# A change to a kernel

A Trainium2 kernel in raw Bass. Each change is traced through the code before it is run; then its result is given, and at the end why.

## The inputs

From the reference program:

~~~python
D_MODEL = 1024
BATCH = 1
SEQ = 512
DEPTH = 2
N_MIXERS = 2
HEAD_DIM = 64
A_Q_HEADS = 12
A_KV_HEADS = 4
A_GROUP = A_Q_HEADS // A_KV_HEADS
WINDOW = 128
BLOCK = 128
SPAN = BLOCK + 2 * WINDOW
B_HEADS = 12
GRID_W = 64
NB_ROWS_MAX = 8
NB_COLS = 16
MEM_HEADS = 4
MEM_LEN = 256
N_BUCKETS = 32
MAX_DISTANCE = 128
D_FF = -(-8 * D_MODEL // (3 * 256)) * 256
RMS_EPS = 1e-6
A_IN = (A_Q_HEADS + 2 * A_KV_HEADS + MEM_HEADS) * HEAD_DIM
B_IN = (3 * B_HEADS + MEM_HEADS) * HEAD_DIM
MIX_WIDTH = (A_Q_HEADS + MEM_HEADS) * HEAD_DIM
NEG = -1e30
DEPTH_2 = 1
CHUNK = 64
RWKV_HEAD_DIM = 64
RWKV_WIDTH = D_MODEL
RWKV_HEADS = RWKV_WIDTH // RWKV_HEAD_DIM
CONV_WIDTH = D_MODEL
CONV_KERNEL = 31
DECAY_LORA = D_MODEL // 16
A_LORA = D_MODEL // 16
V_LORA = D_MODEL // 32
G_LORA = D_MODEL // 8
D_FF_2 = -(-8 * D_MODEL // (3 * 256)) * 256
N_IN_COLS = 3 * RWKV_WIDTH + 2 * CONV_WIDTH + 2 * D_MODEL
LN_EPS = 1e-5
GN_EPS = 64e-5
_drawn_inputs = setup_inputs
def setup_inputs(seed=0):
    out = dict(first_inputs(seed))
    for name, value in second_inputs(seed + 1).items():
        if name != "x":
            out[name + "_2"] = value
    return out
def setup_inputs(seed=0):
    import zlib
    import numpy as np
    out = dict(_drawn_inputs(seed))
    spreads = {}
    factors = {'sink_a': 8.0,
     'post_ffn_norm_2': 3.04,
     'decay_w1_2': 3.373,
     'decay_w2_2': 3.676,
     'gn_w_2': 4.063,
     'gn_b_2': 48.262,
     'conv_b_2': 8.0,
     'conv_ln_b_2': 36.916,
     'conv_ln_w_2': 5.798}
    for name, (base, spread) in spreads.items():
        noise = np.random.default_rng([zlib.crc32(name.encode()), seed]).standard_normal(out[name].shape)
        drawn = base * np.exp(spread * noise) if base else spread * noise
        out[name] = __import__('jax').numpy.asarray(drawn.astype(out[name].dtype))
    for name, factor in factors.items():
        out[name] = (out[name] * factor).astype(out[name].dtype)
    return out
~~~

## The kernel

This version passes the check below. Parts that the changes do not touch are left out, as marked.

~~~python
import numpy as np
import concourse.bass as bass
from concourse import mybir
from contextlib import ExitStack
P = 128
D = 1024
KD = D // P
TOK = 512
NT = TOK // P
HD = 64
HEADS = 12
MEM = 256
# ... lines 13 to 15 left out
RH = D // HD
C = 64
NC = TOK // C
# ... lines 19 to 38 left out
    half = np.arange(P) // HD
# ... lines 40 to 42 left out
    half, exact = 16, 8
# ... lines 44 to 78 left out
M_STRICT, M_INCL, M_UP, M_LOW, M_EYE = 0, 1, 2, 3, 9
class Panel:
    def __init__(self, src, kc, scale=None, split=False):
        self.src, self.kc, self.scale, self.split = src, kc, scale, split
# ... lines 83 to 86 left out
def build(nc, t, out, scratch):
# ... lines 88 to 91 left out
    with ctx:
# ... lines 93 to 96 left out
        sg = Signals()
        base = 16512
        cursor = [base]
        def at(name, shape, offset, dt=f32):
            return nc.alloc_sbuf_tensor_at(name, shape, dt, offset=offset)
        def take(name, shape, dt=f32):
# ... lines 103 to 106 left out
        ident = take("ident", [P, P])
        head_ones = take("head_ones", [P, P])
        masks = take("masks", [P, 10, C])
# ... lines 110 to 120 left out
        decay_end = take("decay_end", [P, KD, NC])
# ... lines 122 to 129 left out
        x_off = cursor[0]
# ... lines 131 to 136 left out
        h_off = cursor[0]
# ... lines 138 to 141 left out
        big = cursor[0]
        unit = 16384
# ... lines 144 to 158 left out
        tok_out = at("tok_out", [P, 2, 8, HD], so + 6208 + 4608)
        rpb_raw = at("rpb_raw", [P, HEADS, 8, 32], so)
        mix_out = at("mix_out", [P, KD, TOK], big)
        mix_sq = at("mix_sq", [P, KD, TOK], big + unit)
        pre_sq = at("pre_sq", [P, KD, TOK], big + 2 * unit)
# ... lines 164 to 168 left out
        x_in = at("x_in", [P, NT, D], big)
        mem_in = at("mem_in", [P, 2, D], big + unit)
        vec_rows = at("vec_rows", [P, 4, P], big + unit + 8192)
        memT = at("memT", [P, KD, MEM], big + 2 * unit)
        mem_sq = at("mem_sq", [P, KD, MEM], big + 2 * unit + 8192)
        mem_t = at("mem_t", [P, KD, MEM], big + 3 * unit)
        u_r, u_k, u_v, u_w, u_kk, u_b = (at(f"u_{n}", [P, KD, TOK], big + i * unit)
# ... lines 176 to 192 stand in the diff
        g2 = at("g2", [P, D], o_mem)
        gate_t = [u_b[:, i, :] for i in range(2)]
        z_t = [z_stage[:, i, :] for i in range(2)]
        lora_t = [u_b[:, 4 + i, :] for i in range(2)]
        end = max(ro, ffo + 8192, so + 12288 + 3072 + 2048)
        assert end <= nc.sbuf_usable_end, (end, nc.sbuf_usable_end)
        ps = ctx.enter_context(nc.psum_tensor("ps", [P, 8, 512], f32))
# ... lines 200 to 206 left out
        def linear(name, version, per_group=1):
            l = Linear(name, version, per_group)
            linears.append(l)
# ... lines 210 to 286 left out
        def units(layer):
            lst = []
            for tile in range(8):
                for e in range(2):
                    for blk in range(NT):
# ... lines 292 to 295 left out
                            u["from"] = (e, qmT[:, tile - 6, :])
# ... lines 297 to 300 left out
                        elif layer == 0:
                            head = 2 * tile + e
                            par, i = (head // 3) % 2, (head // 6) * 3 + head % 3
# ... lines 304 to 313 left out
                        else:
# ... lines 315 to 317 left out
                            u["from"] = (e, qT[:, tile, :])
# ... lines 319 to 325 left out
                            for w in (blk, blk + 1):
                                w0 = max(0, 128 * w - 64)
                                n = min(TOK, 128 * w + 64) - w0
                                u["v"].append((w0 - s0, n, vtok[0:n, w, vc:vc + HD]))
                        lst.append(u)
# ... lines 331 to 337 left out
        V_FIRST = {"mv0": 0, "mv1": 2, "v0": 4, "v1": 6, "end": 12}
        block = ctx.enter_context(nc.Block())
        loaded_at, count = [], [0] * 4
        for p, pan in enumerate(panels):
            count[p % 4] += 32 if pan.split else 16
            loaded_at.append(count[p % 4])
# ... lines 344 to 358 stand in the diff
        def parts(kind, half, i, bank):
# ... lines 360 to 374 stand in the diff
            eng.wait_ge(bank_out[2 * (m % 4) + half], m // 4 + 1)
        def product_out(eng, kind, i):
            half_out(eng, kind, i, 0)
            half_out(eng, kind, i, 1)
        vec_loads = []
        i = 0
        while i < len(VECS):
            name = VECS[i]
            cnt = VECS.count(name)
            if name == "r_k_2":
                rows = t[name][0].rearrange("(c e) n -> c (e n)", e=2)
            else:
                a = t[name] if len(t[name].shape) == 2 else t[name][0]
                rows = a.rearrange("v (c p) -> (v c) p", p=P)
# ... lines 389 to 406 left out
        def scale_by_decay(dve, c):
# ... lines 408 to 414 left out
            nc.vector.tensor_tensor(u_k[:, c, :], u_k[:, c, :], inv, ALU.mult).then_inc(sg["k_tilde"], 1)
        @block.sync
        def _(sp):
# ... lines 418 to 420 left out
            for p, pan in enumerate(panels):
# ... lines 422 to 457 left out
                dst = raw[:, p % 4, 0:pan.kc, :]
                if pan.split:
                    sp.dma_start(dst[:, :, 0:64], pan.src[0]).then_inc(loaded[p % 4], 16)
                    sp.dma_start(dst[:, :, 64:128], pan.src[1]).then_inc(loaded[p % 4], 16)
                else:
                    sp.dma_start(dst, pan.src).then_inc(loaded[p % 4], 16)
# ... lines 464 to 470 left out
        def _(pool):
# ... lines 472 to 493 left out
            def attention(layer):
# ... lines 495 to 502 left out
                def widen(tile):
                    for e in range(2):
                        b, src = ul[8 * tile + 4 * e]["from"]
                        ins = nc.gpsimd.tensor_scalar(q_wide[:, e, tile, :], src, head_ones[:, 64 * b:64 * b + 1], None, ALU.mult)
                    ins.then_inc(sg["q_wide_ready"], 1)
# ... lines 508 to 543 left out
            def b_of(c):
                pool.wait_ge(sg["rk_ready"], c + 1)
                nc.gpsimd.tensor_tensor(u_b[:, c, :], u_b[:, c, :], u_kk[:, c, :], ALU.mult).then_inc(sg["b_ready"], 1)
# ... lines 547 to 553 left out
            for i in range(3 * KD):
                split_lo(L["z"].p0 + i + 2)
                freed(pool, L["z"].g0 + i)
                dst = scratch["z"][i] if i < 2 * KD else scratch["conv"][i - 2 * KD]
                pool.dma_start(dst, z_t[i % 2]).then_inc(sg[f"z_out{i % 2}"], 16)
# ... lines 559 to 564 left out
                for c in EXP_SLOTS.get(i - 1, ()):
                    b_tilde_of(c)
            split_lo(L["rwkv_out"].p0 + 2)
            for par in range(2):
                pool.wait_ge(sg[f"bonus_out{par}"], 16 * KD // 2)
            pool.wait_ge(sg["w_sig"], KD)
# ... lines 571 to 592 stand in the diff
            for par in range(2):
                pool.wait_ge(sg[f"z_out{par}"], 16 * 3 * KD // 2)
            for c in range(KD):
                pool.dma_start(u_kk[:, c, :], scratch["z"][c]).then_inc(sg["merge_in"], 16)
                pool.dma_start(u_w[:, c, :], scratch["z"][KD + c]).then_inc(sg["merge_in"], 16)
                pool.dma_start(u_b[:, c, :], scratch["conv"][c]).then_inc(sg["merge_in"], 16)
            pool.dma_start(x_res[:, :, :], scratch["x"]).then_inc(sg["x_in_again"], 16)
            for c in range(KD):
                split_lo(L["rwkv_out"].p0 + c + 2)
                pool.wait_ge(sg["z_sig"], 2 * (c + 1))
                nc.gpsimd.tensor_tensor(u_b[:, c, :], u_b[:, c, :], u_w[:, c, :], ALU.mult).then_inc(sg["conv_gated"], 1)
# ... lines 604 to 606 left out
            add_residual("out2", u_r)
# ... lines 608 to 610 left out
        def _(act):
# ... lines 612 to 614 left out
            def link(ins):
                own[0] += 1
                ins.then_inc(sg["act_own"], 1)
                act.wait_ge(sg["act_own"], own[0])
            def split_hi(upto):
                while nxt[0] < min(upto, len(panels)):
# ... lines 621 to 628 left out
                    nc.scalar.activation(w_hi[p % 2][:, 0:pan.kc, :], raw[:, p % 4, 0:pan.kc, :],
                                         ACT.Copy).then_inc(hi_done, 1)
# ... lines 631 to 643 left out
            def squares(src, dst, ready, count, width=TOK):
                for c in range(KD):
                    act.wait_ge(ready, count + c + 1)
                    nc.scalar.activation(dst[:, c, 0:width], src[:, c, 0:width], ACT.Square).then_inc(sg["sq_ready"], 1)
# ... lines 648 to 670 left out
            def prenorm_late(version, x_count, gain, name):
                act.wait_ge(used, last_reader[version - 1])
                for c in range(KD):
                    act.wait_ge(sg["x_new"], x_count + c + 1)
                    nc.scalar.activation(h_hi[:, c, :], x_res[:, c, :], ACT.Copy, scale=gain(c)).then_inc(hh, 1)
# ... lines 676 to 678 left out
            def evac_squares(name, dst, sq, permuted=False):
                for i, b in groups(name):
# ... lines 681 to 685 left out
                    nc.scalar.activation(d, src, ACT.Copy).then_inc(bank_free[b], 1)
# ... lines 687 to 698 left out
            def attention(layer):
                b0 = NU * layer
                ul = U[layer]
                def out_of(i):
# ... lines 703 to 707 left out
                    rows = [m for _, m, _ in u["v"]]
# ... lines 709 to 741 left out
            def values(name, width=TOK):
                def turned(c):
                    act.wait_ge(sg["v_turned"], V_FIRST[name] + c + 1)
                    bank, c0 = 4 + 2 * (c % 2), c * P
# ... lines 746 to 749 left out
                    else:
                        dst = vtok[:, 0:NT, c0:c0 + P] if name == "v0" else mv[:, int(name[2]), :, c0:c0 + P]
# ... lines 752 to 805 left out
            for i, b in groups("lora"):
                if i % 2:
                    nc.scalar.activation(lora_t[0], ps[:, b, :], ACT.Copy).then_inc(bank_free[b], 1)
                    act.wait_ge(sg["lora_sum"], i // 2 + 1)
                    if i == 1:
                        nc.scalar.activation(lora_wa[0:64, :], lora_t[1][0:64, :], ACT.Tanh)
                        nc.scalar.activation(lora_wa[64:P, :], lora_t[1][64:P, :], ACT.Copy).then_inc(sg["lora_ready"], 1)
# ... lines 813 to 849 left out
            def decay_of(c):
# ... lines 851 to 857 left out
                nc.scalar.activation(decay_end[:, c, :], cum[:, :, C - 1], ACT.Exp, scale=-DECAY).then_inc(sg["decay"], 1)
            def staged(i, b):
                if i >= 2:
                    act.wait_ge(sg[f"z_out{i % 2}"], 16 * (i // 2))
                nc.scalar.activation(z_t[i % 2], ps[:, b, :], ACT.Copy).then_inc(bank_free[b], 1)
            def beside(i):
                if i == 2:
                    mean()
                if i == 5:
                    for c in range(KD):
                        act.wait_ge(sg["conv_centered"], c + 1)
                        nc.scalar.activation(u_w[:, c, :], u_kk[:, c, :], ACT.Square).then_inc(sg["conv_sq"], 1)
# ... lines 870 to 882 left out
                for c in W_SLOTS.get(i, ()):
                    w_of(c)
                for c in EXP_SLOTS.get(i, ()):
                    decay_of(c)
            act.wait_ge(sg["x_out"], 16)
            for i, b in groups("z"):
                staged(i, b)
                beside(i)
            act.wait_ge(used, last_reader[8])
            high(9, u_w)
            for i, b in groups("conv_out"):
                staged(2 * KD + i, b)
                beside(2 * KD + i)
# ... lines 896 to 914 stand in the diff
                    nc.scalar.activation(u_k[:, c, :], u_r[:, c, :], ACT.Square).then_inc(sg["y_sq"], 1)
                if c >= 2 and c < KD + 2:
                    act.wait_ge(sg["y_sq_sums"], c - 1)
                    if c >= 4:
                        act.wait_ge(sg["y_rec"], c - 3)
                    nc.scalar.activation(head_stat[:, c % 2, 0, 0:8], ps[:, (6, 2)[c % 2], 0:8], ACT.Sqrt,
                                         scale=1.0 / HD, bias=eps[:, 2:3]).then_inc(sg["y_std"], 1)
            act.wait_ge(sg["merge_in"], 16 * 3 * KD)
            for c in range(KD):
                act.wait_ge(sg["t_ready"], n["t"] + c + 1)
                nc.scalar.activation(h_hi[:, c, :], u_r[:, c, :], ACT.Copy).then_inc(hh, 1)
                for gate in (u_kk, u_w):
# ... lines 927 to 936 left out
            for i in range(NT):
                act.wait_ge(sg["out_t"], i + 1)
                nc.scalar.activation(out_s[:, i, 0:512], ps[:, i, :], ACT.Copy).then_inc(sg["out_ready0"], 1)
        @block.vector
        def _(dve):
            n = {"rms": 0, "spread": 0, "hid": 0, "step": 0, "post": 0, "gate": 0, "pre": 0}
            own = [0]
            def link(ins):
                own[0] += 1
                ins.then_inc(sg["dve_own"], 1)
                dve.wait_ge(sg["dve_own"], own[0])
# ... lines 948 to 954 left out
            def sum_squares(sq):
                for c in range(KD - 1):
                    n["post"] += 1
                    dve.wait_ge(sg["post_sq"], n["post"])
                    if c:
                        dve.wait_ge(sg["sum_step"], n["step"])
                        nc.vector.tensor_tensor(sq[:, 0, :], sq[:, 0, :], sq[:, c, :], ALU.add).then_inc(sg["sum_step"], 1)
                        n["step"] += 1
                n["post"] += 1
            def low(version, src, gain=None, width=TOK):
                for c in range(KD):
                    dve.wait_ge(hh, KD * version + c + 1)
                    a, hi, lo = src[:, c, 0:width], h_hi[:, c, 0:width].bitcast(f32), h_lo[:, c, 0:width]
                    if gain:
                        nc.vector.scalar_tensor_tensor(lo, a, gain(c), hi, ALU.mult, ALU.subtract).then_inc(hl, 1)
                    else:
                        nc.vector.tensor_tensor(lo, a, hi, ALU.subtract).then_inc(hl, 1)
            def low_of_chunk(version, src, gain, c):
                dve.wait_ge(hh, KD * version + c + 1)
                nc.vector.scalar_tensor_tensor(h_lo[:, c, :], src[:, c, :], gain(c), h_hi[:, c, :].bitcast(f32),
                                               ALU.mult, ALU.subtract).then_inc(hl, 1)
            def sum_pre(c):
                n["pre"] += 1
                dve.wait_ge(sg["pre_sq"], n["pre"])
                if c:
# ... lines 980 to 982 left out
                    ins = nc.vector.tensor_tensor(o, pre_sq[:, c, :], a, ALU.add)
                    if c < KD - 1:
                        link(ins)
                    else:
                        ins.then_inc(sg["pre_sum"], 1)
            def residual(post, late=None):
# ... lines 989 to 993 left out
                for c in range(KD + 4):
                    if post and c < KD:
                        freed(dve, L[name].g0 + c)
                        nc.vector.scalar_tensor_tensor(src[:, c, :], src[:, c, :], gain(c), ps[:, 5, :],
                                                       ALU.mult, ALU.mult).then_inc(sg["post_scaled"], 1)
# ... lines 999 to 1086 left out
            for i, e in enumerate((EPS_RMS, EPS_LN, EPS_GN)):
                ins = nc.vector.memset(eps[:, i:i + 1], e)
# ... lines 1089 to 1172 left out
            for i in range(3 * KD):
# ... lines 1174 to 1177 left out
                nc.vector.scalar_tensor_tensor(u[:, c, 1:TOK], ps[:, g % 4, 0:TOK - 1], vec("mu_rkv_2", c, which),
                                               u[:, c, 1:TOK], ALU.mult, ALU.add).then_inc(bank_free[g % 4], 1)
                conv(6)
            conv(len(conv_steps))
            def add_up(src, ready):
                acc = ps[:, 6, :]
                for c in range(1, KD):
# ... lines 1185 to 1187 left out
                    ins = nc.vector.tensor_tensor(o, src[:, c, :], a, ALU.add)
                    if c < KD - 1:
                        link(ins)
                ins.then_inc(sg["conv_sum"], 1)
# ... lines 1192 to 1222 left out
            def bonus_of(c):
# ... lines 1224 to 1226 left out
                nc.vector.tensor_tensor(tmp_flat[4 + c % 2], u_v[:, c, :], ps[:, 7, :], ALU.mult).then_inc(sg["bonus_v"], 1)
# ... lines 1228 to 1240 left out
            for i in (0, 2):
                ins = nc.vector.memset(tmp[i][:, :, 0:1], 1.0)
            ins.then_inc(sg["temps_free"], 1)
            dve.wait_ge(sg["starts_loaded"], 16)
            for c in range(KD + 2):
                if c < KD:
                    dve.wait_ge(sg["w_sig"], c + 1)
                    nc.vector.tensor_tensor_scan(u_w[:, c, :], starts[:, :], u_w[:, c, :], 0.0, ALU.mult, ALU.add
                                                 ).then_inc(sg["cum_ready"], 1)
                if c >= 2:
                    scale_by_decay(dve, c - 2)
            for par in range(2):
# ... lines 1253 to 1302 stand in the diff
                    dve.wait_ge(sg["y_sums"], c + 1)
                    nc.vector.scalar_tensor_tensor(u_r[:, c, :], ps[:, 4 + c % 2, :], -1.0 / HD, u_r[:, c, :], ALU.mult,
                                                   ALU.add).then_inc(sg["y_centered"], 1)
                if 2 <= c < KD + 2:
                    k = c - 2
                    dve.wait_ge(sg["y_std"], k + 1)
# ... lines 1309 to 1311 left out
                if c >= 4:
                    k = c - 4
                    y = u_r[:, k, :]
                    dve.wait_ge(sg["y_spread"], k + 1)
                    nc.vector.scalar_tensor_tensor(y, y, vec("gn_w_2", k), ps[:, (3, 7)[k % 2], :], ALU.mult, ALU.mult
# ... lines 1317 to 1322 left out
                    nc.vector.tensor_tensor(y, y, ps[:, k % 2, :], ALU.mult).then_inc(sg["t_ready"], 1)
            low(10, u_r)
            for c in range(KD):
# ... lines 1326 to 1332 left out
                nc.vector.tensor_tensor(u_kk[:, c, :], u_kk[:, c, :], u_b[:, c, :], ALU.add).then_inc(sg["t_ready"], 1)
# ... lines 1334 to 1340 left out
        def _(pe):
            n = {"sum": 0, "hid": 0, "post": 0, "t": 0, "copies": 0, "sq": 0, "step": 0, "out": 0, "pre": 0}
            def chunk_sums(src, first, last, blocks=NT):
                for j in range(blocks):
                    ins = nc.tensor.matmul(ps[:, 4, j:j + 1], src[:, j * P:(j + 1) * P], ones_col[:, 0:1],
                                           start=(first and j == 0), stop=(last and j == blocks - 1))
                if last:
                    n["sum"] += 1
                    ins.then_inc(sg["sums_done"], 1)
# ... lines 1350 to 1380 left out
            def project(name, width=TOK, between=None):
                l = L[name]
                for i in range(l.groups):
# ... lines 1384 to 1386 left out
                    for q in range(l.per_group):
# ... lines 1388 to 1392 left out
                        for k in range(pan.kc):
# ... lines 1394 to 1404 left out
                            first, end = q == 0 and k == 0, q == l.per_group - 1 and k == pan.kc - 1
# ... lines 1406 to 1474 left out
            def values(name, width=TOK):
                l = L[name]
                def turn(c):
# ... lines 1478 to 1482 left out
                    bank = 4 + 2 * (c % 2)
# ... lines 1484 to 1596 left out
            def beside(i):
# ... lines 1598 to 1617 left out
                for c in W_SLOTS.get(i, ()):
                    pre_w(c)
            project("z", between={i: (lambda i=i: beside(i)) for i in range(2 * KD)})
            project("conv_out", between={i: (lambda i=i: beside(2 * KD + i)) for i in range(KD)})
            pe.wait_ge(*reader[0])
# ... lines 1623 to 1629 stand in the diff
                for half in range(2):
                    bank = banks[half]
                    if m >= 4:
# ... lines 1633 to 1720 stand in the diff
            pe.wait_ge(sg["g2_loaded"], 16)
            def gate(c):
                nc.tensor.matmul(ps[:, c % 2, :], g2[:, c * P:(c + 1) * P], lora_g[:, :], start=True, stop=True
                                 ).then_inc(sg["gate_done"], 1)
            for c in range(KD + 3):
                if c < KD:
                    if c >= 2:
                        pe.wait_ge(sg["y_centered"], c - 1)
                    nc.tensor.matmul(ps[:, 4 + c % 2, :], head_ones[:, :], u_r[:, c, :], start=True, stop=True
                                     ).then_inc(sg["y_sums"], 1)
                if 2 <= c < KD + 2:
# ... lines 1732 to 1735 left out
                    for j in range(NT):
                        last = nc.tensor.matmul(ps[:, (6, 2)[k % 2], 2 * j:2 * j + 2], u_k[:, k, j * P:(j + 1) * P], head_ones[:, 0:P:HD],
# ... lines 1738 to 1774 left out
def kernel(**inputs):
# ... lines 1776 to 1792 left out
    for name, shape in (("tvec", (HEADS, 16, 512)), ("rpb_rows", (16, 8 * (HEADS * 8 * 31 + 16) + 16)), ("x", (P, KD, TOK)), ("z", (2 * KD, P, TOK)),
                        ("conv", (KD, P, TOK)), ("bonus", (KD, P, TOK))):
        scratch[name] = nc.dram_tensor("scratch_" + name, shape, f32, kind="Internal").ap()
# ... lines 1796 to 1799 left out
~~~

## The check

Each version is built for the chip and then run in the instruction-level simulator with its race detector on. The run must end, and the outputs must be finite and agree with the reference within bounds. A version can fail by a data race, a semaphore race, a deadlock, NaN or inf, wrong values, a read of memory that it has not written, or a refusal by the build. The simulator fills memory that was never written with NaN and refuses most reads of bytes that still belong to an earlier tile. The race detector takes semaphore waits and drains, with what follows from them, as order. Queue order serves between TensorE's matmuls and transposes, except in the row-tile case below; on another engine it does not order a compute instruction's write after an earlier compute instruction's read, whatever the distance. It also counts as data races, when nothing orders them, two engines on one PSUM bank and 32-partition quadrant, reads included; two matmuls from different row tiles of one tiling mode into one bank and quadrant; and two Pool instructions in which different Q7 cores both read or both write the same 16 partitions, the cores being counted from each operand's start partition. A wait on an engine's compute instruction covers its earlier compute instructions. Most reads of SBUF or PSUM bytes last written under another tensor's name are refused, padding included.

## Change 1, to the kernel above

~~~diff
--- before.py
+++ after.py
@@ -176,17 +176,13 @@
                                          for i, n in enumerate(("r", "k", "v", "w", "kk", "b")))
         ro = big + 6 * unit
         wk = {}
-        o = h_off
-        for n, shape in (("lab_eye", [P, RH, 2 * C]), ("triT", [P, RH, 2 * C]), ("lak", [P, 2, RH, C]),
-                         ("mrbk", [P, 2, RH, C])):
+        for n, shape, o in (("lab_eye", [P, RH, C], h_off), ("triT", [P, 2, RH, C], h_off + 4096),
+                            ("tri", [P, RH, C], h_off + 12288), ("z", [P, RH, C], h_off + 16384),
+                            ("lak", [P, RH, C], h_off + 20480), ("xx", [P, 2, RH, C], h_off + 24576),
+                            ("mrbk", [P, 2, 2, RH, C], x_off), ("bk", [P, 2, RH, C], x_off + 16384),
+                            ("uv", [P, 2, 2, RH, C], big + 3 * unit)):
             wk[n] = at("wk_" + n, shape, o)
-            o += 8192
-        wk["bk"] = at("wk_bk", [P, 2, RH, C], x_off)
-        wk["tri"] = at("wk_tri", [P, RH, C], x_off + 8192)
-        wk["z"] = at("wk_z", [P, RH, C], x_off + 12288)
-        wk["uv"] = at("wk_uv", [P, 2, RH, C], big + 3 * unit)
-        wk["xx"] = at("wk_xx", [P, RH, C], big + 3 * unit + 8192)
-        state = at("state", [P, KD, 2 * HD], big + 3 * unit + 12288)
+        state = at("state", [P, KD, HD], x_off + 24576)
         tmp = [at(f"tmp{i}", [P, NC, C + 1], x_off + 2112 * i) for i in range(10)]
         starts = at("starts", [P, TOK], x_off + 2112 * 10)
         z_stage = at("z_stage", [P, 2, TOK], x_off + 2112 * 10 + 2048)
@@ -344,15 +340,31 @@
         lora = L["lora"]
         def freed(eng, g):
             eng.wait_ge(bank_free[g % 4], g // 4 + 1)
+        LEVELS = 5
+        def inverse(j):
+            first = [[("labT", j), ("lakT", j)], [("v", j)], [("mr", (j, 0))], [("tri_first", j)]]
+            for l in range(1, LEVELS + 1):
+                first.append([("z", (j, l))])
+                first.append([("tri", (j, l)), ("triT", (j, l))] if l < LEVELS else [("triT", (j, l))])
+            return first
+        def chain(j):
+            return [(k, i) for i in (2 * j, 2 * j + 1) for k in ("x", "u", "ys")]
         products = []
-        for j in range(NC // 2):
-            products += [(k, j) for k in ("labT", "lakT", "mrbT", "mrkT", "v", "b_tok", "k_tok", "tri_first")]
-            for l in range(1, 6):
-                products += [("z", (j, l)), ("tri", (j, l)), ("triT", (j, l))]
-                if l == 1:
-                    products += [("lv", j)]
-            for i in (2 * j, 2 * j + 1):
-                products += [("x", i), ("u", i), ("ys", i)]
+        for j in range(NC // 2 + 1):
+            here = inverse(j) if j < NC // 2 else []
+            beside = {}
+            if j < NC // 2:
+                beside = {2: [("mr", (j, 1))], 4: [], 12: [("lv", j)]}
+            if j:
+                if j < NC // 2:
+                    after = (0, 3, 5, 7, 9, 11)
+                    for k, p in zip(after, chain(j - 1)):
+                        beside[k] = beside.get(k, []) + [p]
+                    beside[4] = [("bk", (j - 1, 0)), ("bk", (j - 1, 1))]
+                else:
+                    products += [("x", 2 * j - 2), ("bk", (j - 1, 0)), ("bk", (j - 1, 1))] + chain(j - 1)[1:]
+            for k, group in enumerate(here):
+                products += group + beside.get(k, [])
         product_at = {p: m for m, p in enumerate(products)}
         def side(block):
             return slice(64 * block, 64 * block + 64)
@@ -360,15 +372,16 @@
             hs = slice(8 * half, 8 * half + 8)
             src = ps[:, bank, :].rearrange("p (h n) -> p h n", n=C)
             if kind == "u":
-                return [(wk["uv"][side(i % 2), i % 2, hs, :], src[side(i % 2)])]
-            if kind in ("tri", "lv"):
-                return [(wk[{"lv": "xx"}.get(kind, kind)][:, hs, :], src)]
+                return [(wk["uv"][side(i % 2), i // 2 % 2, i % 2, hs, :], src[side(i % 2)])]
+            if kind == "tri":
+                return [(wk["tri"][:, hs, :], src)]
             if kind == "triT":
-                by_chunk = ps[:, bank, :].rearrange("p (c b s) -> p c b s", b=2, s=C)
-                return [(wk["triT"][side(cb), 8 * half + e:8 * half + 8:2, C * cb:C * cb + C], by_chunk[side(e), :, cb, :])
-                        for cb in range(2) for e in range(2)]
-            name, other = {"v": ("uv", 1), "b_tok": ("bk", 0), "k_tok": ("bk", 1)}[kind]
-            return [(wk[name][side(cb ^ other), cb, hs, :], src[side(cb)]) for cb in range(2)]
+                return [(wk["triT"][:, i[0] % 2, hs, :], src)]
+            if kind == "lv":
+                return [(wk["xx"][:, i % 2, hs, :], src)]
+            if kind == "bk":
+                return [(wk["bk"][:, i[1], half::2, :], src)]
+            return [(wk["uv"][side(1 - cb), i % 2, cb, half::2, :], src[side(1 - cb)]) for cb in range(2)]
         bank_out = [sg[f"bank_out{i}"] for i in range(8)]
         def half_out(eng, kind, i, half):
             m = product_at[(kind, i)]
@@ -571,22 +584,18 @@
             pool.wait_ge(sg["b_tilde"], KD)
             pool.wait_ge(sg["k_tilde"], KD)
             pool.dma_start(g2[:, :], t["g_2_2"][0]).then_inc(sg["g2_loaded"], 16)
-            nc.gpsimd.memset(wk["lab_eye"][:, :, :], 0.0)
-            nc.gpsimd.memset(wk["triT"][:, :, :], 0.0).then_inc(sg["cleared"], 1)
             for j in range(NC // 2):
-                for half in range(2):
-                    half_out(pool, "labT", j, half)
-                    for cb in range(2):
-                        w = wk["lab_eye"][side(cb), half::2, C * cb:C * cb + C]
-                        ins = nc.gpsimd.tensor_tensor(w, w, masks[side(cb), M_EYE:M_EYE + 1, :].broadcast_to([64, 8, C]), ALU.add)
-                    ins.then_inc(sg["lab_eye"], 1)
+                for e in range(2):
+                    half_out(pool, "labT", j, e)
+                    w = wk["lab_eye"][:, e::2, :]
+                    nc.gpsimd.tensor_tensor(w, w, masks[:, M_EYE:M_EYE + 1, :].broadcast_to([P, 8, C]), ALU.add
+                                            ).then_inc(sg["lab_eye"], 1)
                 pool.wait_ge(sg["lab_eye"], 2 * j + 2)
                 for half in range(2):
-                    for cb in range(2):
-                        b = (side(cb), slice(8 * half, 8 * half + 8), slice(C * cb, C * cb + C))
-                        ins = nc.gpsimd.tensor_tensor(wk["triT"][b], wk["lab_eye"][b],
-                                                      masks[side(cb), M_UP:M_UP + 1, :].broadcast_to([64, 8, C]), ALU.mult)
-                    ins.then_inc(sg["triT_first"], 1)
+                    hs = slice(8 * half, 8 * half + 8)
+                    nc.gpsimd.tensor_tensor(wk["triT"][:, j % 2, hs, :], wk["lab_eye"][:, hs, :],
+                                            masks[:, M_UP:M_UP + 1, :].broadcast_to([P, 8, C]), ALU.mult
+                                            ).then_inc(sg["triT_first"], 1)
             product_out(pool, "ys", NC - 1)
             for c in range(KD):
                 pool.dma_start(u_v[:, c, :], scratch["bonus"][c]).then_inc(sg["bonus_in"], 16)
@@ -896,19 +905,20 @@
             for par in range(2):
                 act.wait_ge(sg[f"bonus_out{par}"], 16 * KD // 2)
             act.wait_ge(sg["x_out"], 16)
-            act.wait_ge(sg["cleared"], 2)
+            for par in range(2):
+                act.wait_ge(sg[f"z_out{par}"], 16 * 3 * KD // 2)
             for m, (kind, i) in enumerate(products):
-                if kind not in ("v", "b_tok", "k_tok", "tri", "triT", "lv", "u", "ys"):
-                    continue
-                act.wait_ge(sg["product_done"], 2 * m + 2)
-                bank = 2 * (m % 4) + 1
-                if kind == "ys":
-                    nc.scalar.activation(u_r[:, :, i * C:(i + 1) * C], ps[:, bank, :].rearrange("p (c n) -> p c n", n=C),
-                                         ACT.Copy).then_inc(bank_out[bank], 1)
-                    continue
-                for dst, src in parts(kind, 1, i, bank):
-                    ins = nc.scalar.activation(dst, src, ACT.Copy)
-                ins.then_inc(bank_out[bank], 1)
+                for half in range(2):
+                    bank = 2 * (m % 4) + half
+                    if kind == "ys" and half == 0:
+                        act.wait_ge(sg["product_done"], 2 * m + 1)
+                        nc.scalar.activation(u_r[:, :, i * C:(i + 1) * C], ps[:, bank, :].rearrange("p (c n) -> p c n", n=C),
+                                             ACT.Copy).then_inc(bank_out[bank], 1)
+                    if kind in ("v", "bk", "triT", "lv", "u") or (kind == "tri" and half == 1):
+                        act.wait_ge(sg["product_done"], 2 * m + half + 1)
+                        for dst, src in parts(kind, half, i, bank):
+                            ins = nc.scalar.activation(dst, src, ACT.Copy)
+                        ins.then_inc(bank_out[bank], 1)
             for c in range(KD + 3):
                 if c < KD:
                     act.wait_ge(sg["y_centered"], c + 1)
@@ -1253,50 +1263,45 @@
                 dve.wait_ge(sg[f"bonus_out{par}"], 16 * KD // 2)
             dve.wait_ge(sg["x_out"], 16)
             dve.wait_ge(sg["b_tilde"], KD)
-            nc.vector.memset(wk["lak"][:, :, :, :], 0.0)
-            nc.vector.memset(wk["uv"][:, :, :, :], 0.0)
-            nc.vector.memset(state[:, :, :], 0.0).then_inc(sg["cleared"], 1)
-            dve.wait_ge(sg["cleared"], 2)
+            for par in range(2):
+                dve.wait_ge(sg[f"z_out{par}"], 16 * 3 * KD // 2)
+            nc.vector.memset(state[:, :, :], 0.0).then_inc(sg["state_clear"], 1)
             def heads(bank, r):
                 return ps[r, bank, :].rearrange("p (h n) -> p h n", n=C)
             def mask(i, r):
                 return masks[r, i:i + 1, :].broadcast_to([r.stop - r.start, 8, C])
+            dve.wait_ge(sg["state_clear"], 1)
             for m, (kind, i) in enumerate(products):
-                banks = (2 * (m % 4), 2 * (m % 4) + 1)
                 for half in range(2):
                     hs = slice(8 * half, 8 * half + 8)
-                    if half == 1 and kind not in ("labT", "lakT", "mrbT", "mrkT", "tri_first", "z", "x"):
-                        continue
-                    dve.wait_ge(sg["product_done"], 2 * m + half + 1)
-                    bank = banks[half]
-                    if kind in ("labT", "lakT", "mrbT", "mrkT"):
-                        for cb in range(2):
-                            block = cb if kind in ("labT", "mrbT") else 1 - cb
-                            r = side(block)
-                            if kind == "labT":
-                                dst = wk["lab_eye"][r, half::2, C * cb:C * cb + C]
-                            else:
-                                dst = wk["lak" if kind == "lakT" else "mrbk"][r, cb, half::2, :]
-                            mk = M_STRICT if kind in ("labT", "lakT") else M_INCL
-                            ins = nc.vector.tensor_tensor(dst, heads(bank, r), mask(mk, r), ALU.mult)
-                    elif kind in ("tri_first", "z"):
-                        mk, dst = (M_LOW, wk["tri"]) if kind == "tri_first" else (M_LOW + i[1], wk["z"])
-                        ins = nc.vector.tensor_tensor(dst[:, hs, :], heads(bank, slice(0, P)), mask(mk, slice(0, P)), ALU.mult)
+                    bank = 2 * (m % 4) + half
+                    whole = slice(0, P)
+                    if kind in ("labT", "lakT", "mr", "tri_first", "z"):
+                        dve.wait_ge(sg["product_done"], 2 * m + half + 1)
+                        mk, dst = {"labT": (M_STRICT, wk["lab_eye"][:, half::2, :]), "lakT": (M_STRICT, wk["lak"][:, half::2, :]),
+                                   "tri_first": (M_LOW, wk["tri"][:, hs, :])}.get(kind, (None, None))
+                        if kind == "mr":
+                            mk, dst = M_INCL, wk["mrbk"][:, i[0] % 2, i[1], half::2, :]
+                        if kind == "z":
+                            mk, dst = M_LOW + i[1], wk["z"][:, hs, :]
+                        nc.vector.tensor_tensor(dst, heads(bank, whole), mask(mk, whole), ALU.mult).then_inc(bank_out[bank], 1)
+                    elif kind == "tri" and half == 0:
+                        dve.wait_ge(sg["product_done"], 2 * m + 1)
+                        for dst, src in parts(kind, 0, i, bank):
+                            ins = nc.vector.tensor_copy(dst, src)
+                        ins.then_inc(bank_out[bank], 1)
                     elif kind == "x":
+                        dve.wait_ge(sg["product_done"], 2 * m + half + 1)
                         if half == 0:
                             product_out(dve, "lv", i // 2)
                         r = side(i % 2)
-                        ins = nc.vector.tensor_tensor(wk["xx"][r, hs, :], heads(bank, r), wk["xx"][r, hs, :], ALU.add)
-                    elif kind == "ys":
-                        for e in range(2):
-                            s = state[side(e), :, HD * e:HD * e + HD]
-                            link(nc.vector.tensor_tensor(s, s, heads(bank, side(e)), ALU.add))
-                            ins = nc.vector.tensor_tensor(s, s, decay_end[side(e), :, i:i + 1].broadcast_to([64, KD, C]),
-                                                          ALU.mult)
-                    else:
-                        for dst, src in parts(kind, 0, i, bank):
-                            ins = nc.vector.tensor_copy(dst, src)
-                    ins.then_inc(bank_out[bank], 1)
+                        x = wk["xx"][r, i // 2 % 2, half::2, :]
+                        nc.vector.tensor_tensor(x, heads(bank, r), x, ALU.add).then_inc(bank_out[bank], 1)
+                    elif kind == "ys" and half == 1:
+                        dve.wait_ge(sg["product_done"], 2 * m + 2)
+                        link(nc.vector.tensor_tensor(state[:, :, :], state[:, :, :], heads(bank, whole), ALU.add))
+                        nc.vector.tensor_tensor(state[:, :, :], state[:, :, :], decay_end[:, :, i:i + 1].broadcast_to([P, KD, HD]),
+                                                ALU.mult).then_inc(bank_out[bank], 1)
             product_out(dve, "ys", NC - 1)
             for c in range(KD + 4):
                 if c < KD:
@@ -1623,7 +1628,7 @@
             pe.wait_ge(sg["w_sig"], KD)
             pe.wait_ge(sg["b_tilde"], KD)
             pe.wait_ge(sg["k_tilde"], KD)
-            pe.wait_ge(sg["cleared"], 2)
+            pe.wait_ge(sg["state_clear"], 1)
             all_freed("conv_out")
             for m, (kind, i) in enumerate(products):
                 banks = (2 * (m % 4), 2 * (m % 4) + 1)
@@ -1633,88 +1638,101 @@
                         pe.wait_ge(bank_out[bank], m // 4)
                     c_of = range(4 * half, 4 * half + 4)
                     h_of = range(8 * half, 8 * half + 8)
-                    if kind in ("v", "b_tok", "k_tok"):
-                        src = {"v": u_v, "b_tok": u_b, "k_tok": u_k}[kind]
-                        for c in c_of:
-                            last = nc.tensor.transpose(ps[:, bank, (c % 4) * P:(c % 4 + 1) * P],
-                                                       src[:, c, i * P:(i + 1) * P], ident[:, :])
-                    elif kind in ("labT", "lakT", "mrbT", "mrkT"):
-                        a, b = {"labT": (u_b, u_kk), "lakT": (u_k, u_kk), "mrbT": (u_b, u_r), "mrkT": (u_k, u_r)}[kind]
+                    both = [(h, cb) for h in h_of for cb in range(2)]
+                    def tile_of(h):
+                        return slice((h % 8) * C, (h % 8 + 1) * C)
+                    def tokens(j, cb):
+                        return slice((2 * j + cb) * C, (2 * j + cb + 1) * C)
+                    if kind == "v":
                         for c in range(KD):
                             for cb in range(2):
-                                tk = slice((2 * i + cb) * C, (2 * i + cb + 1) * C)
-                                block = cb if kind in ("labT", "mrbT") else 1 - cb
-                                last = nc.tensor.matmul(ps[side(block), bank, c * C:(c + 1) * C], a[side(half), c, tk],
-                                                        b[side(half), c, tk], start=True, stop=True)
+                                last = nc.tensor.matmul(ps[side(1 - cb), bank, c * C:(c + 1) * C], u_v[side(half), c, tokens(i, cb)],
+                                                        masks[side(half), M_EYE, :], start=True, stop=True)
+                    elif kind == "bk":
+                        for c in range(KD):
+                            for src, rows in ((u_b, i[1]), (u_k, 1 - i[1])):
+                                last = nc.tensor.matmul(ps[side(rows), bank, c * C:(c + 1) * C], src[side(half), c, tokens(*i)],
+                                                        masks[side(half), M_EYE, :], start=True, stop=True)
+                    elif kind in ("labT", "lakT"):
+                        src, other = {"labT": (u_b, 0), "lakT": (u_k, 1)}[kind]
+                        for c in range(KD):
+                            for cb in range(2):
+                                tk = tokens(i, cb)
+                                last = nc.tensor.matmul(ps[side(cb ^ other), bank, c * C:(c + 1) * C], src[side(half), c, tk],
+                                                        u_kk[side(half), c, tk], start=True, stop=True)
+                    elif kind == "mr":
+                        tk = tokens(*i)
+                        for c in range(KD):
+                            for src, rows in ((u_b, i[1]), (u_k, 1 - i[1])):
+                                last = nc.tensor.matmul(ps[side(rows), bank, c * C:(c + 1) * C], src[side(half), c, tk],
+                                                        u_r[side(half), c, tk], start=True, stop=True)
                     elif kind == "tri_first":
                         pe.wait_ge(sg["lab_eye"], 2 * i + 2)
-                        for h in h_of:
-                            last = nc.tensor.matmul(ps[:, bank, (h % 8) * C:(h % 8 + 1) * C], wk["lab_eye"][:, h, :],
-                                                    masks[:, M_EYE, :], start=True, stop=True)
+                        for h, cb in both:
+                            last = nc.tensor.matmul(ps[side(cb), bank, tile_of(h)], wk["lab_eye"][side(cb), h, :],
+                                                    masks[side(cb), M_EYE, :], start=True, stop=True)
                     elif kind == "z":
                         j, l = i
                         half_out(pe, *(("tri_first", j) if l == 1 else ("tri", (j, l - 1))), half)
-                        for h in h_of:
-                            last = nc.tensor.matmul(ps[:, bank, (h % 8) * C:(h % 8 + 1) * C], wk["lab_eye"][:, h, :],
-                                                    wk["tri"][:, h, :], start=True, stop=True)
-                    elif kind == "tri":
+                        for h, cb in both:
+                            last = nc.tensor.matmul(ps[side(cb), bank, tile_of(h)], wk["lab_eye"][side(cb), h, :],
+                                                    wk["tri"][side(cb), h, :], start=True, stop=True)
+                    elif kind in ("tri", "triT"):
                         j, l = i
                         half_out(pe, "z", i, half)
                         if l == 1:
                             pe.wait_ge(sg["triT_first"], 2 * j + half + 1)
                         else:
                             half_out(pe, "triT", (j, l - 1), half)
-                        for h in h_of:
-                            last = nc.tensor.matmul(ps[:, bank, (h % 8) * C:(h % 8 + 1) * C], wk["triT"][:, h, :],
-                                                    wk["z"][:, h, :], start=True, stop=True)
-                    elif kind == "triT":
-                        half_out(pe, "tri", i, half)
-                        for c in c_of:
-                            last = nc.tensor.transpose(ps[:, bank, (c % 4) * P:(c % 4 + 1) * P],
-                                                       wk["tri"][:, 2 * c:2 * c + 2, :].rearrange("p h t -> p (h t)"), ident[:, :])
+                        for h, cb in both:
+                            a, b = wk["triT"][side(cb), j % 2, h, :], wk["z"][side(cb), h, :]
+                            if kind == "triT":
+                                a, b = b, a
+                            last = nc.tensor.matmul(ps[side(cb), bank, tile_of(h)], a, b, start=True, stop=True)
                     elif kind == "lv":
                         if half == 0:
                             product_out(pe, "lakT", i)
-                        half_out(pe, "v", i, half)
+                            product_out(pe, "v", i)
+                        for h, cb in both:
+                            last = nc.tensor.matmul(ps[side(cb), bank, tile_of(h)], wk["lak"][side(1 - cb), h, :],
+                                                    wk["uv"][side(1 - cb), i % 2, cb, h, :], start=True, stop=True)
+                    elif kind == "x":
+                        cb = i % 2
+                        if i:
+                            half_out(pe, "ys", i - 1, 1)
+                        for c in range(KD):
+                            last = nc.tensor.matmul(ps[side(cb), bank, c * C:(c + 1) * C],
+                                                    u_kk[side(half), c, i * C:(i + 1) * C], state[side(half), c, :],
+                                                    start=True, stop=True)
+                    elif kind == "u":
+                        j, cb = i // 2, i % 2
+                        if half == 0:
+                            product_out(pe, "x", i)
+                        half_out(pe, "triT", (j, LEVELS), half)
                         for h in h_of:
-                            for cb in range(2):
-                                last = nc.tensor.matmul(ps[side(cb), bank, (h % 8) * C:(h % 8 + 1) * C],
-                                                        wk["lak"][:, cb, h, :], wk["uv"][:, cb, h, :], start=True, stop=True)
+                            last = nc.tensor.matmul(ps[side(cb), bank, tile_of(h)], wk["triT"][side(cb), j % 2, h, :],
+                                                    wk["xx"][side(cb), j % 2, h, :], start=True, stop=True)
                     else:
                         j, cb = i // 2, i % 2
-                        tk = slice(i * C, (i + 1) * C)
-                        if kind == "x":
-                            if i:
-                                half_out(pe, "ys", i - 1, 0)
-                            for c in c_of:
-                                last = nc.tensor.matmul(ps[side(cb), bank, (c % 4) * P:(c % 4 + 1) * P], u_kk[:, c, tk],
-                                                        state[:, c, :], start=True, stop=True)
-                        elif kind == "u":
-                            if half == 0:
-                                y_bank = 2 * ((m + 1) % 4) + 1
-                                pe.wait_ge(bank_out[y_bank], (m + 1) // 4)
-                                for c in range(KD):
-                                    nc.tensor.matmul(ps[:, y_bank, c * C:(c + 1) * C], state[:, c, :], u_r[:, c, tk],
-                                                     start=(c == 0), stop=False)
-                            half_out(pe, "x", i, half)
-                            half_out(pe, "triT", (j, 5), half)
-                            half_out(pe, "lv", j, half)
-                            for h in h_of:
-                                last = nc.tensor.matmul(ps[side(cb), bank, (h % 8) * C:(h % 8 + 1) * C],
-                                                        wk["triT"][:, h, C * cb:C * cb + C], wk["xx"][:, h, :],
+                        if half == 0:
+                            product_out(pe, "mr", (j, cb))
+                            for c in range(KD):
+                                for e in range(2):
+                                    nc.tensor.matmul(ps[side(e), bank, c * C:(c + 1) * C], state[side(e), c, :],
+                                                     u_r[side(e), c, i * C:(i + 1) * C], start=(c == 0), stop=False)
+                            product_out(pe, "u", i)
+                            product_out(pe, "v", j)
+                        else:
+                            product_out(pe, "bk", (j, cb))
+                        for h in range(RH):
+                            c, e = h // 2, h % 2
+                            dst = ps[side(e), bank, c * C:(c + 1) * C]
+                            if half == 1:
+                                last = nc.tensor.matmul(dst, wk["bk"][:, cb, h, :], wk["uv"][:, j % 2, cb, h, :],
                                                         start=True, stop=True)
-                        else:
-                            product_out(pe, "u", i)
-                            for k2 in (("v", "b_tok", "k_tok"), ("mrbT", "mrkT"))[half]:
-                                product_out(pe, k2, j)
-                            for h in range(RH):
-                                c, e = h // 2, h % 2
-                                dst = ps[side(e), bank, c * C:(c + 1) * C]
-                                if half == 0:
-                                    last = nc.tensor.matmul(dst, wk["bk"][:, cb, h, :], wk["uv"][:, cb, h, :], start=True, stop=True)
-                                else:
-                                    last = nc.tensor.matmul(dst, wk["uv"][:, cb, h, :], wk["mrbk"][:, cb, h, :],
-                                                            start=False, stop=(c == KD - 1))
+                            else:
+                                last = nc.tensor.matmul(dst, wk["uv"][:, j % 2, cb, h, :], wk["mrbk"][:, j % 2, cb, h, :],
+                                                        start=False, stop=(c == KD - 1))
                     last.then_inc(sg["product_done"], 1)
             for m in range(len(products) - 4, len(products)):
                 product_out(pe, *products[m])
~~~

### Trace

1. Hunks in order.
 - Layout: `wk` tensors are reshaped and moved to `h_off`, `x_off` and `big + 3 * unit`; `state` shrinks to `[P, KD, HD]` at `x_off + 24576`.
 - Product list: the chain of pair j-1 is interleaved with the inverse of pair j; `mr` and `bk` are new kinds, and the last `tri` level is gone.
 - `parts`: new destinations with pair parity.
 - Pool: no memsets; whole-partition `lab_eye` and `triT` work.
 - ACT: `z_out` waits added; it evacuates `v`, `bk`, `triT`, `lv`, `u`, `tri` half 1 and `ys` half 0.
 - DVE: `z_out` waits, `state_clear`, new evacuations.
 - PE: waits on `state_clear`; most matmuls use 64-row tiles.

2. Bytes. At `h_off`: `lab_eye` 0-4096, `triT` 4096-12288, `tri` to 16384, `z` to 20480, `lak` to 24576, `xx` to 32768. The old four tensors also ended at 32768. At `x_off`: `mrbk` 0-16384, `bk` 16384-24576, `state` 24576-26624. The old `tmp`, `starts` and `z_stage` end at 27264, so the new users stay inside a range already in use. `uv` is 2·2·16·64·4 = 16384, exactly the `u_w` unit.

3. Do `bk` and `state` trample live data? `z_stage` spans 23168-27264. Its DMA readers signal `z_out0/1`, 12 each, which makes 192; the waits are `16 * 3 * KD // 2` = 192 on both ACT and DVE. `starts` is read by the DVE scan, before the `k_tilde` increments that PE waits for. Bonus DMAs out of `tmp` are waited for with `bonus_out`. DVE's own `tmp` reads and Pool's are behind `k_tilde` and `b_tilde`, which PE waits for before product 0; every evacuation then waits for `product_done`. The bodies of `decay_of` and `b_tilde_of` are not printed.

4. Removed "cleared" waits. Pool's memset of `lab_eye` is gone, and its first touch follows `half_out(pool, "labT", 0, e)`. DVE's first write there follows `product_done`, behind all earlier PE reads of the h region. The `uv` memset is gone, so first writes must cover the reads. `v` writes rows `side(1 - cb)` and `u` rows `side(cb)` of slot `[j%2, cb]`; `lv` reads only `side(1 - cb)`, and `ys` reads both after waiting for `u` and `v`. `state` is fully memset, and PE waits for `state_clear`. No unwritten byte is read.

5. Order for j = 0: labT, lakT, v, mr(0,0), mr(0,1), tri_first, z1, tri1, triT1, ..., z5, lv, triT5. For j = 1: labT, lakT, x0, v, mr, mr, tri_first, u0, z1, bk(0,0), bk(0,1), tri1, triT1, ys0, z2, tri2, triT2, x1, z3, tri3, triT3, u1, z4, tri4, triT4, ys1, z5, lv, triT5. The tail is x6, bk(3,0), bk(3,1), u6, ys6, x7, u7, ys7. Keys are unique and every producer precedes its consumer. The total is 4·29 = 116 products, so `product_done` ends at 232.

6. Is each `bank_out` raised once per product? DVE does both halves of labT, lakT, mr, tri_first, z and x. ACT does both of v, bk, triT, lv and u. `tri` is split DVE/ACT, and `ys` ACT/DVE. Before writing product m, PE waits for `bank_out[bank] >= m // 4`, so increments by different engines on one semaphore are ordered. One engine reads each bank in each round. The final four drain waits name ys6, x7, u7 and ys7, all of which increment.

7. Buffer reuse. An evacuation of product m follows all PE work up to m. `lak`(j+1) is written after lv(j). `bk`(j) is written in block j+1, after ys(2j-1) of block j. `mrbk`, `uv`, `xx` and `triT` have two slots, because pair j is still read in block j+1; slot j%2 is rewritten only in block j+2, after ys(2j+1). With single slots, v(1) would destroy what ys0 reads, but `i % 2` selects the other slot. `tri`(j,l) is overwritten after z(j,l) read it, and `z` after both tri and triT read it.

8. Pool versus others. The `triT` seed waits for `lab_eye >= 2j+2`, so its read follows Pool's own writes. PE takes `triT_first >= 2j+half+1` before tri(j,1), so ACT's triT(j,1) write is behind the seed. DVE's next `lab_eye` write is behind PE's waits for both. All Pool operands start at partition 0, so the cores do not cross.

9. Row tiles in one bank and quadrant? v, bk, labT, lakT, mr and x use rows `side(half)` only, and each half has its own bank. tri_first, z, tri, triT and u use rows `side(cb)` into `side(cb)`. lv uses rows `side(1 - cb)` into `side(cb)`, one row tile per quadrant. ys half 0 first uses rows `side(e)` into `side(e)`, then full 128-row matmuls into the same quadrants. Those are two tiling modes, not two row tiles of one mode, so the named conflict does not apply and queue order serves. This is the least certain place.

10. Accumulation flags in ys half 0: `start=(c == 0)` occurs once for e=0 and once for e=1. The Trainium skill's PSUM page says the bits are cleared for the bank only on the quadrants written, so e=1 leaves e=0's bits. For c = 1..7 the bits are clear and the data overwrites; the `uv`/`mrbk` products then add. The state update is in the other bank.

11. Algebra. `tri` = triTᵀz and `triT` = zᵀtriT are transposes of each other, so the old PE transpose is replaced exactly. Level 5 needs only triT, which `u` reads; the masks reach `M_LOW + 5` = 8. Row order: `bk` and `mrbk` put b at `side(cb)` and k at the other side, matching u and v. x in bank half, column c is head 2c+half, and `half::2` stores it so; u, lv and tri use `hs` with `tile_of(h)`. `state` row block e, column c is head 2c+e, with `decay_end` laid out alike.

12. State ordering. x(i) waits for ys(i-1) half 1; ys half 0 reads state before DVE updates it on `2m+2`. The add is linked before the multiply. DVE's x waits for lv on both halves. u waits for both x halves and for its triT half. No wait points at a later product, so no cycle forms.

13. Operands. Both matmul operands share their start partition (`masks[side(half), M_EYE, :]` with `u_v[side(half)]`), outputs start at 0 or 64, and each DVE op has at most one PSUM input. After ys7, Pool's reloads of `u_w` and `x_res` follow both halves of `ys`.

14. Weighing: no fault followed. The riskiest new access is the full-row accumulation in ys onto 64-row partial sums, closed by the differing tiling mode and the flags of step 10; next is `state` over `z_stage`, closed by `dve.wait_ge(sg[f"z_out{par}"], 16 * 3 * KD // 2)`. The version is expected to pass.

Verdict before the run: it passes the check (chance of passing: 82 in 100).

### Result

The version passed the check. It also gave the right result on a Trainium2 chip.

## Why change 1 passed

A near version failed with a data race:

~~~text
PsumBankConflict: PSUM bank conflict (core 0): PE WRITE(ps) and the earlier PE WRITE(ps) both use PSUM bank 4, partitions 64-95, and nothing orders them: the earlier instruction is PE instruction #7386 and engine PE is only synchronized with PE instructions through #7321. PSUM collision: two Tensor Engine matmuls from different row tiles (stationary operands at SBUF partitions 0 and 64, tiling mode 64x64) write the same PSUM bank quadrant (partitions 64-127 and 64-127) without ordering. The PE array runs different row tiles of one tiling mode concurrently; on trn2 this is NRT error 1004 (PSUM_COLLISION) at 4 or more fp32 columns per matmul and silently wrong sums at 1-2 columns.
[cut]
~~~

From that version to this one:

~~~diff
--- before.py
+++ after.py
@@ -381,6 +381,6 @@
                 return [(wk["xx"][:, i % 2, hs, :], src)]
             if kind == "bk":
-                return [(wk["bk"][:, i[1], hs, :], src)]
-            return [(wk["uv"][side(1 - cb), i % 2, cb, hs, :], src[side(1 - cb)]) for cb in range(2)]
+                return [(wk["bk"][:, i[1], half::2, :], src)]
+            return [(wk["uv"][side(1 - cb), i % 2, cb, half::2, :], src[side(1 - cb)]) for cb in range(2)]
         bank_out = [sg[f"bank_out{i}"] for i in range(8)]
         def half_out(eng, kind, i, half):
@@ -1645,14 +1645,13 @@
                         return slice((2 * j + cb) * C, (2 * j + cb + 1) * C)
                     if kind == "v":
-                        for h, cb in both:
-                            rows = side(h % 2)
-                            last = nc.tensor.matmul(ps[side(1 - cb), bank, tile_of(h)], u_v[rows, h // 2, tokens(i, cb)],
-                                                    masks[rows, M_EYE, :], start=True, stop=True)
+                        for c in range(KD):
+                            for cb in range(2):
+                                last = nc.tensor.matmul(ps[side(1 - cb), bank, c * C:(c + 1) * C], u_v[side(half), c, tokens(i, cb)],
+                                                        masks[side(half), M_EYE, :], start=True, stop=True)
                     elif kind == "bk":
-                        for h in h_of:
-                            rows = side(h % 2)
-                            for src, block in ((u_b, i[1]), (u_k, 1 - i[1])):
-                                last = nc.tensor.matmul(ps[side(block), bank, tile_of(h)], src[rows, h // 2, tokens(*i)],
-                                                        masks[rows, M_EYE, :], start=True, stop=True)
+                        for c in range(KD):
+                            for src, rows in ((u_b, i[1]), (u_k, 1 - i[1])):
+                                last = nc.tensor.matmul(ps[side(rows), bank, c * C:(c + 1) * C], src[side(half), c, tokens(*i)],
+                                                        masks[side(half), M_EYE, :], start=True, stop=True)
                     elif kind in ("labT", "lakT"):
                         src, other = {"labT": (u_b, 0), "lakT": (u_k, 1)}[kind]
@@ -1694,5 +1693,5 @@
                         if half == 0:
                             product_out(pe, "lakT", i)
-                        half_out(pe, "v", i, half)
+                            product_out(pe, "v", i)
                         for h, cb in both:
                             last = nc.tensor.matmul(ps[side(cb), bank, tile_of(h)], wk["lak"][side(1 - cb), h, :],
~~~

It could most easily have broken where 64-row matmuls share a bank. The rule is in the Trainium skill's PSUM page and in the message: two row tiles of one tiling mode must not write one bank and quadrant without ordering. TensorE queue order does not cover that pair.

Kind `v` keeps to it with `u_v[side(half), c, tokens(i, cb)]` and `masks[side(half), M_EYE, :]`. All 16 matmuls into one bank come from one row tile, and `bk` does the same. `half::2` in `parts` stores bank `half`, column c as head 2c+half. Since each bank now holds every second head, `lv` waits for `product_out(pe, "v", i)`, both halves.

The near version looped over `both` with `rows = side(h % 2)`. For cb = 0, h = 0 reads rows 0-63 and h = 1 reads rows 64-127, both writing `ps[side(1), bank]`. `v` of pair 0 is product 2, so its half 0 uses bank 4. That matches the message's bank 4, partitions 64-127, stationary operands at 0 and 64 and mode 64x64. The message names no kind, so this pair is likely.

The kernel before the change used full-row `nc.tensor.transpose` for `v`, `b_tok` and `k_tok`, so no two row tiles met there.

The trace in hindsight. The forecast was right. Step 9 decided it: `v`, `bk`, `labT`, `lakT`, `mr` and `x` use rows `side(half)`, one row tile per bank; `lv` has one per quadrant. Recounts hold: 29 products for each of 4 pairs, 116 in all, `product_done` ending at 232, and 12 increments of 16 making 192. One index in step 7 is off: `z`(j,l) waits for and reads `tri`(j,l-1), so `tri`(j,l) is read by `z`(j,l+1) and overwritten after that; the reuse is still safe. 

Step 14 ranked the full-row accumulation in `ys` as riskiest, while the near fault sat in the `v` and `bk` loops, which step 9 closed in one line. The pass settles the `ys` doubt for the checker, and the correct chip run supports it for this kernel. Step 3 noted that the bodies of `decay_of` and `b_tilde_of` are left out.

To carry over. When full-row transposes become 64-row matmuls, list for each PSUM bank and quadrant the start partitions of the stationary operands, and require that no two row tiles of one tiling mode write one bank and quadrant without ordering. If that regroups heads between banks, recheck the evacuation index and whether each reader waits for both halves.
